# Rework of the ordered tail of the down projections and the hand-over into the next norm: one more K block in the ordered part, split weights kept in slots and in spare norm storage, a deeper activation-pair pool

A Trainium2 kernel in Tile, reviewed for correctness before it was run.

## The reference

~~~python
import jax, jax.numpy as jnp
from jax import lax
import numpy as np
D_MODEL = 2048
BATCH = 1
SEQ = 256
DEPTH = 1
RET_HEADS = 8
RET_QK_DIM = 128
RET_V_DIM = 256
RET_CHUNK = 128
RET_ROPE_BASE = 10000.0
SWA_Q_HEADS = 32
SWA_KV_HEADS = 8
SWA_HEAD_DIM = 64
SWA_WINDOW = 128
SWA_BLOCK = 128
D_FF = 5632
NORM_EPS = 1e-6
NEG_INF = -1e30
RET_QK_W = RET_HEADS * RET_QK_DIM
RET_V_W = RET_HEADS * RET_V_DIM
SWA_Q_W = SWA_Q_HEADS * SWA_HEAD_DIM
SWA_KV_W = SWA_KV_HEADS * SWA_HEAD_DIM
IN_SIZES = [RET_QK_W, RET_QK_W, RET_V_W, RET_V_W, SWA_Q_W, SWA_KV_W, SWA_KV_W, D_MODEL, D_MODEL]
IN_WIDTH = sum(IN_SIZES)
IN_SPLITS = [int(v) for v in np.cumsum(IN_SIZES)[:-1]]
N_MOD = 9
kernel_name = 'hybrid_retention_swa_macaron_adaln'
def rms_norm(x, gain):
    xf = x.astype(jnp.float32)
    y = xf * lax.rsqrt(jnp.mean(xf * xf, axis=-1, keepdims=True) + NORM_EPS)
    return (y * gain.astype(jnp.float32)).astype(x.dtype)
def modulate(h, shift, scale):
    return h * (1.0 + scale[:, None, :]) + shift[:, None, :]
def swiglu(h, w_gu, w_down):
    gate, up = jnp.split(h @ w_gu, 2, axis=-1)
    return (jax.nn.silu(gate) * up) @ w_down
def rotary(t, pos):
    half = t.shape[-1] // 2
    inv_freq = 1.0 / (RET_ROPE_BASE ** (jnp.arange(half, dtype=jnp.float32) / half))
    ang = pos[:, None] * inv_freq[None, :]
    cos = jnp.cos(ang)[None, :, None, :]
    sin = jnp.sin(ang)[None, :, None, :]
    t1, t2 = t[..., :half], t[..., half:]
    return jnp.concatenate([t1 * cos - t2 * sin, t2 * cos + t1 * sin], axis=-1)
def retention_chunkwise(q, k, v):
    b, s, h, dk = q.shape
    dv = v.shape[-1]
    C = RET_CHUNK
    n = s // C
    log_gamma = jnp.log(1.0 - 2.0 ** (-5.0 - jnp.arange(h, dtype=jnp.float32)))
    idx = jnp.arange(C, dtype=jnp.float32)
    diff = idx[:, None] - idx[None, :]
    intra_decay = jnp.where(diff[None] >= 0,
                            jnp.exp(log_gamma[:, None, None] * jnp.maximum(diff, 0.0)[None]), 0.0)
    k = k * (dk ** -0.5)
    qc = q.reshape(b, n, C, h, dk)
    kc = k.reshape(b, n, C, h, dk)
    vc = v.reshape(b, n, C, h, dv)
    scores = jnp.einsum('bnqhd,bnkhd->bnhqk', qc, kc) * intra_decay[None, None]
    intra = jnp.einsum('bnhqk,bnkhe->bnqhe', scores, vc)
    k_decay = jnp.exp(log_gamma[None, :] * (C - 1.0 - idx[:, None]))
    chunk_kv = jnp.einsum('bnkhd,kh,bnkhe->nbhde', kc, k_decay, vc)
    chunk_decay = jnp.exp(log_gamma * C)[None, :, None, None]
    def step(state, kv):
        return chunk_decay * state + kv, state
    _, prev = lax.scan(step, jnp.zeros((b, h, dk, dv), jnp.float32), chunk_kv)
    q_decay = jnp.exp(log_gamma[None, :] * (idx[:, None] + 1.0))
    cross = jnp.einsum('bnqhd,nbhde->bnqhe', qc, prev) * q_decay[None, None, :, :, None]
    return (intra + cross).reshape(b, s, h, dv)
def swa_with_sinks(q, k, v, sinks):
    b, s, hq, d = q.shape
    hkv = k.shape[2]
    g = hq // hkv
    L = SWA_BLOCK
    n = s // L
    qb = q.reshape(b, n, L, hkv, g, d)
    def band(t):
        tp = jnp.pad(t, ((0, 0), (L, 0), (0, 0), (0, 0)))
        prev = tp[:, :s].reshape(b, n, L, hkv, d)
        cur = t.reshape(b, n, L, hkv, d)
        return jnp.concatenate([prev, cur], axis=2)
    kb, vb = band(k), band(v)
    logits = jnp.einsum('bnqhgd,bnkhd->bnhgqk', qb, kb).astype(jnp.float32) * (d ** -0.5)
    iq = jnp.arange(L)[:, None]
    ik = jnp.arange(2 * L)[None, :]
    rel = iq + L - ik
    blk = jnp.arange(n)[:, None, None]
    valid = (rel >= 0)[None] & (rel < SWA_WINDOW)[None] & (blk * L - L + ik[None] >= 0)
    logits = jnp.where(valid[None, :, None, None], logits, NEG_INF)
    sink = jnp.broadcast_to(sinks.reshape(hkv, g).astype(jnp.float32)[None, None, :, :, None, None],
                            logits.shape[:-1] + (1,))
    probs = jax.nn.softmax(jnp.concatenate([logits, sink], axis=-1), axis=-1)[..., :-1]
    out = jnp.einsum('bnhgqk,bnkhd->bnqhgd', probs.astype(v.dtype), vb)
    return out.reshape(b, s, hq * d)
def token_mixing(h, w_in, w_ret_branch, w_swa_branch, w_out, sinks):
    b, s, _ = h.shape
    rq, rk, rv, rg, sq, sk, sv, gl_ret, gl_swa = jnp.split(h @ w_in, IN_SPLITS, axis=-1)
    pos = jnp.arange(s, dtype=jnp.float32)
    rq = rotary(rq.reshape(b, s, RET_HEADS, RET_QK_DIM).astype(jnp.float32), pos)
    rk = rotary(rk.reshape(b, s, RET_HEADS, RET_QK_DIM).astype(jnp.float32), pos)
    rv = rv.reshape(b, s, RET_HEADS, RET_V_DIM).astype(jnp.float32)
    ro = retention_chunkwise(rq, rk, rv)
    ro = ro * lax.rsqrt(jnp.mean(ro * ro, axis=-1, keepdims=True) + NORM_EPS)
    ro = (jax.nn.silu(rg.astype(jnp.float32)) * ro.reshape(b, s, RET_V_W)).astype(h.dtype)
    y_ret = ro @ w_ret_branch
    so = swa_with_sinks(sq.reshape(b, s, SWA_Q_HEADS, SWA_HEAD_DIM),
                        sk.reshape(b, s, SWA_KV_HEADS, SWA_HEAD_DIM),
                        sv.reshape(b, s, SWA_KV_HEADS, SWA_HEAD_DIM), sinks)
    y_swa = so @ w_swa_branch
    merged = jax.nn.sigmoid(gl_ret) * y_ret + jax.nn.sigmoid(gl_swa) * y_swa
    return merged @ w_out
def setup_inputs(seed: int = 0) -> dict:
    key = jax.random.key(seed)
    ks = jax.random.split(key, 18)
    f32 = jnp.float32
    D = D_MODEL
    def nrm(k, shape, scale):
        return jax.random.normal(k, shape, f32) * scale
    return {
        'x': nrm(ks[0], (BATCH, SEQ, D), 1.0),
        'c': nrm(ks[1], (BATCH, D), 1.0),
        'w_ada': nrm(ks[2], (DEPTH, D, N_MOD * D), 0.5 * D ** -0.5),
        'b_ada': nrm(ks[3], (DEPTH, N_MOD * D), 0.01),
        'norm_ffn1': 1.0 + nrm(ks[4], (DEPTH, D), 0.02),
        'w_ffn1_gu': nrm(ks[5], (DEPTH, D, 2 * D_FF), D ** -0.5),
        'w_ffn1_down': nrm(ks[6], (DEPTH, D_FF, D), D_FF ** -0.5),
        'norm_mix': 1.0 + nrm(ks[7], (DEPTH, D), 0.02),
        'w_in': nrm(ks[8], (DEPTH, D, IN_WIDTH), D ** -0.5),
        'w_ret_branch': nrm(ks[9], (DEPTH, RET_V_W, D), RET_V_W ** -0.5),
        'w_swa_branch': nrm(ks[10], (DEPTH, SWA_Q_W, D), SWA_Q_W ** -0.5),
        'w_out': nrm(ks[11], (DEPTH, D, D), D ** -0.5),
        'sinks': nrm(ks[12], (DEPTH, SWA_Q_HEADS), 1.0),
        'norm_ffn2': 1.0 + nrm(ks[13], (DEPTH, D), 0.02),
        'w_ffn2_gu': nrm(ks[14], (DEPTH, D, 2 * D_FF), D ** -0.5),
        'w_ffn2_down': nrm(ks[15], (DEPTH, D_FF, D), D_FF ** -0.5),
        'norm_final': 1.0 + nrm(ks[16], (D,), 0.02),
    }
def reference(x, c, w_ada, b_ada, norm_ffn1, w_ffn1_gu, w_ffn1_down, norm_mix, w_in,
              w_ret_branch, w_swa_branch, w_out, sinks, norm_ffn2, w_ffn2_gu, w_ffn2_down,
              norm_final):
    b = x.shape[0]
    c_act = jax.nn.silu(c)
    for l in range(DEPTH):
        mod = (c_act @ w_ada[l] + b_ada[l]).reshape(b, N_MOD, D_MODEL)
        h = modulate(rms_norm(x, norm_ffn1[l]), mod[:, 0], mod[:, 1])
        x = x + 0.5 * mod[:, 2][:, None, :] * swiglu(h, w_ffn1_gu[l], w_ffn1_down[l])
        h = modulate(rms_norm(x, norm_mix[l]), mod[:, 3], mod[:, 4])
        x = x + mod[:, 5][:, None, :] * token_mixing(h, w_in[l], w_ret_branch[l], w_swa_branch[l],
                                                      w_out[l], sinks[l])
        h = modulate(rms_norm(x, norm_ffn2[l]), mod[:, 6], mod[:, 7])
        x = x + 0.5 * mod[:, 8][:, None, :] * swiglu(h, w_ffn2_gu[l], w_ffn2_down[l])
    return rms_norm(x, norm_final)
_drawn_inputs = setup_inputs
def setup_inputs(seed=0):
    import zlib
    import numpy as np
    out = dict(_drawn_inputs(seed))
    spreads = {}
    factors = {'b_ada': 6.85,
     'norm_ffn1': 8.0,
     'norm_mix': 8.0,
     'sinks': 64.0,
     'norm_ffn2': 21.86,
     'norm_final': 8.57}
    for name, (base, spread) in spreads.items():
        noise = np.random.default_rng([zlib.crc32(name.encode()), seed]).standard_normal(out[name].shape)
        drawn = base * np.exp(spread * noise) if base else spread * noise
        out[name] = __import__('jax').numpy.asarray(drawn.astype(out[name].dtype))
    for name, factor in factors.items():
        out[name] = (out[name] * factor).astype(out[name].dtype)
    return out
~~~

## The kernel before

This version passed the check below.

Parts that the change does not touch are left out, as marked.

~~~python
from contextlib import ExitStack
import numpy as np
import concourse.bass as bass
import concourse.tile as tile
from concourse import mybir
from concourse._compat import with_exitstack
F32 = mybir.dt.float32
F32R = mybir.dt.float32r
U16 = mybir.dt.uint16
AF = mybir.ActivationFunctionType
ALU = mybir.AluOpType
AX = mybir.AxisListType
PSUM = bass.MemoryType.PSUM
P = 128
S = 256
D = 2048
DFF = 5632
NT = S // P
KD = D // P
KF = DFF // P
CH = 512
KB = 4
EPS = 1e-6
RAWS = 4
EARLY = 6
RH, RDK, RDV = 8, 128, 256
QH, KVH, HD = 32, 8, 64
O_RQ, O_RK, O_RV, O_RG = 0, 1024, 2048, 4096
O_SQ, O_SK, O_SV, O_GR, O_GS = 6144, 8192, 8704, 9216, 11264
C_ID = 0
C_COS = C_ID + P
C_SIN = C_COS + NT * 64
C_MASK = C_SIN + NT * 64
C_DEC = C_MASK + 3 * P
C_END = C_DEC + RH * 2 * P
def constants():
# ... lines 37 to 43 left out
    causal = np.where(i[None, :] <= i[:, None], 0.0, -1e30).astype(f)
    before = np.where(i[None, :] > i[:, None], 0.0, -1e30).astype(f)
    lg = np.log(1.0 - 2.0 ** (-5.0 - np.arange(RH, dtype=np.float64)))
    dq = i[None, :] - i[:, None]
# ... lines 48 to 52 left out
    return np.ascontiguousarray(
        np.concatenate(
            [
# ... lines 56 to 58 left out
                causal,
                before,
                causal,
                dec.reshape(P, -1),
# ... lines 63 to 65 left out
    )
@with_exitstack
def layer_kernel(
    ctx: ExitStack,
    tc: tile.TileContext,
    x,
    c,
    w_ada,
    b_ada,
    norm_ffn1,
    w_ffn1_gu,
    w_ffn1_down,
    norm_mix,
    w_in,
    w_ret_branch,
    w_swa_branch,
    w_out,
    sinks,
    norm_ffn2,
    w_ffn2_gu,
    w_ffn2_down,
    norm_final,
    consts,
    out,
):
    nc = tc.nc
    ctx.enter_context(tc.manual_schedule(engines={mybir.EngineType.SP}))
    b_ada = b_ada[0]
    one = ctx.enter_context(tc.tile_pool(name="one", bufs=1))
    raws = ctx.enter_context(tc.tile_pool(name="raws", bufs=RAWS))
    wsp = ctx.enter_context(tc.tile_pool(name="wsp", bufs=3))
    asp = ctx.enter_context(tc.tile_pool(name="asp", bufs=2))
    slots = ctx.enter_context(tc.tile_pool(name="slots", bufs=4))
    tmp = ctx.enter_context(tc.tile_pool(name="tmp", bufs=5))
    two = ctx.enter_context(tc.tile_pool(name="two", bufs=2))
    psa = ctx.enter_context(tc.tile_pool(name="psa", bufs=4, space=PSUM))
    psm = ctx.enter_context(tc.tile_pool(name="psm", bufs=2, space=PSUM))
    psd = ctx.enter_context(tc.tile_pool(name="psd", bufs=2, space=PSUM))
    uid = [0]
    def nm(s):
        uid[0] += 1
        return f"{s}_{uid[0]}"
    def acc_bank():
        return psa.tile([P, CH], F32, tag="acc", name=nm("pa"))
    def bank():
        return psm.tile([P, CH], F32, tag="ps", name=nm("ps"))
    def side_bank():
        return psd.tile([P, CH], F32, tag="pd", name=nm("pd"))
    def t512():
        return tmp.tile([P, CH], F32, tag="t512", name=nm("t"))
    def a512():
        return t512()
    def slot():
        return slots.tile([P, KD * S], F32, tag="slot", name=nm("slot"))
    def small(n, tag):
        return two.tile([P, n], F32, tag=tag, name=nm(tag))
    small_c = one.tile([P, C_DEC], F32, tag="small_c", name="small_c")
    ident = small_c[:, C_ID : C_ID + P]
    c_row = one.tile([P, D], F32, tag="row", name="c_row")[0:1, :]
    nc.sync.dma_start(c_row, c)
    b_rows = b_ada.rearrange("(k p) -> k p", p=P)
    rows = t512()
    def small_loads():
# ... lines 129 to 135 left out
    x_sb = one.tile([P, NT, D], F32, tag="x", name="x_sb")
    eps = one.tile([P, 1], F32, tag="eps", name="eps")
# ... lines 138 to 140 left out
    sink_b = one.tile([P, QH], F32, tag="sink", name="sink_b")
    cact = one.tile([P, D], F32, tag="cact", name="cact")
    for j in range(D // CH):
        pt = acc_bank()
        nc.tensor.matmul(pt, ones, c_row[:, j * CH : (j + 1) * CH], start=True, stop=True)
        nc.scalar.activation(cact[:, j * CH : (j + 1) * CH], pt, AF.Silu)
    gains = one.tile([P, 3, KD], F32, tag="gains", name="gains")
    bcols = one.tile([P, 9, KD], F32, tag="bcols", name="bcols")
# ... lines 149 to 161 left out
    modc = one.tile([P, 9, KD], F32, tag="modc", name="modc")
    AQ = 4
# ... lines 164 to 180 left out
    def ada_sums():
        return two.tile([P, KD, AQ], F32, tag="sums", name=nm("sums"))
# ... lines 183 to 188 left out
    def raw_row():
        raw = raws.tile([P, KB, CH], F32, tag="raw", name=nm("raw"))
        return raw.rearrange("p k n -> p (k n)")
    def two_rows():
        both = slot()
        turn = [both[:, :D], both[:, D:]]
        def place():
            turn.append(turn.pop(0))
            return turn[-1]
        return place
    def conditioning(outputs, place, ahead, behind):
        tiles = [(m, k) for m, _, _ in outputs for k in range(KD)]
        held = {}
        step = 0
        for m, gain, row in outputs:
            sums = ada_sums()
            for k in range(KD):
                for q in range(AQ):
                    for i in range(step // AQ, min((step + ahead) // AQ + 1, len(tiles))):
                        if i not in held:
                            held[i] = place()
                            ada_load(*tiles[i], held[i])
                    if behind is not None and step < 2 * AQ:
                        with tc.issue_after(behind.ins):
                            ada_pass(k, held[step // AQ], sums, q)
                    else:
                        ada_pass(k, held[step // AQ], sums, q)
                    step += 1
                    if k == KD - 1 and q == AQ - 1:
                        ada_end(m, slice(0, KD), sums, gain)
# ... lines 219 to 227 left out
    def gate_row():
        return one.tile([P, D], F32, tag="row", name=nm("row"))
    gate_d = [tc.dram_tile([D], F32, name=f"gate_d{i}") for i in range(3)]
    def gate_load(row, m):
        nc.gpsimd.dma_start(row, gate_d[m // 3][None, :].broadcast_to([P, D]))
    pace = {"steps": iter(()), "rate": 0.0, "due": 0.0, "behind": None}
    def set_pace(outputs, halves, place, ahead):
        assert next(pace["steps"], None) is None
        pace["steps"] = conditioning(outputs, place, ahead, pace["behind"])
        pace["rate"] = len(outputs) * KD * AQ / halves
        pace["due"] = 0.0
    def tick():
        pace["due"] += pace["rate"]
        while pace["due"] >= 1.0:
            pace["due"] -= 1.0
            next(pace["steps"], None)
    side = []
    def step():
        while side:
            try:
# ... lines 248 to 251 left out
    def load(w, kb, c0):
        raw = raws.tile([P, KB, CH], F32, tag="raw", name=nm("raw"))
        nc.sync.dma_start(
            raw,
            w[kb * KB * P : (kb + 1) * KB * P, c0 : c0 + CH].rearrange(
                "(k p) n -> p k n", p=P
            ),
        )
        return raw
    def products(banks, ah, al, wh, wl, starts, ends, halves=range(NT)):
        n = ah.shape[1]
        for j in range(n):
            first, last = starts and j == 0, ends and j == n - 1
            for t in halves:
                ts = slice(t * P, (t + 1) * P)
                ps = banks[t]
                nc.tensor.matmul(ps, ah[:, j, ts], wh[:, j, :], start=first, stop=False)
                nc.tensor.matmul(ps, al[:, j, ts], wh[:, j, :], start=False, stop=False)
                nc.tensor.matmul(ps, ah[:, j, ts], wl[:, j, :], start=False, stop=last)
    def split(pool, tag, src, n, hi_engine="act"):
        k = src.shape[1]
        hi = pool.tile([P, 2, n], F32R, tag=tag + "h", name=nm(tag + "h"))[:, :k, :]
        lo = pool.tile([P, 2, n], F32R, tag=tag + "l", name=nm(tag + "l"))[:, :k, :]
        nc.scalar.copy(hi, src)
        nc.vector.tensor_sub(lo, src, hi.bitcast(F32))
        return hi, lo
    def pair_tile():
        return asp.tile([P, 2, CH], F32, tag="a", name=nm("a"))
    class Held:
        def __init__(self):
            self.hi = one.tile([P, KD, S], F32R, tag="hh", name=nm("hh"))
            self.lo = one.tile([P, KD, S], F32R, tag="hl", name=nm("hl"))
        def pair(self, k2):
            return self.hi[:, 2 * k2 : 2 * k2 + 2, :], self.lo[:, 2 * k2 : 2 * k2 + 2, :]
    class Whole:
        def __init__(self, tiles):
            self.tiles = tiles
        def pair(self, k2, home=None):
            t = self.tiles[k2 * 2 // KD]
            j = (2 * k2) % KD
            v = t.rearrange("p (k s) -> p k s", s=S)[:, j : j + 2, :]
            if home is None:
                home = pair_tile()
            hi, lo = (
                home[:, i].rearrange("p (k s) -> p k s", k=2).bitcast(F32R) for i in range(2)
            )
            nc.scalar.copy(hi, v)
            nc.vector.tensor_sub(lo, v, hi.bitcast(F32))
            return hi, lo
    def gemm_part(act, w, col0s, banks, kb, KT):
        pairs = [act.pair(kb * 2 + h) for h in range(2)]
        for i, c0 in enumerate(col0s):
            raw = load(w, kb, c0)
            for h in range(2):
                wh, wl = split(wsp, "w", raw[:, 2 * h : 2 * h + 2, :], CH)
                ah, al = pairs[h]
                products(
                    banks[i], ah, al, wh, wl, kb + h == 0, kb * KB + 2 * h + 2 == KT
                )
                tick()
    def gemm(act, w, col0s, KT=KD):
        banks = [[acc_bank() for _ in range(NT)] for _ in col0s]
        for kb in range(KT // KB):
            gemm_part(act, w, col0s, banks, kb, KT)
            step()
        return banks
    def home_tile():
        return slots.tile([P, 2, KD * P], F32R, tag="slot", name=nm("home"))
    def weight(w, kb, c0, home=None):
        raw = load(w, kb, c0)
        def part(h):
            src = raw[:, 2 * h : 2 * h + 2, :]
            if home is None:
                return split(wsp, "w", src, CH)
            hi, lo = (
                home[:, i].rearrange("p (k n) -> p k n", n=CH)[:, 2 * h : 2 * h + 2, :]
                for i in range(2)
            )
            nc.scalar.copy(hi, src)
            nc.vector.tensor_sub(lo, src, hi.bitcast(F32))
            return hi, lo
        return part
    def transpose_to(dest, src_of, n, ps=None):
        ps = ps or bank()
        for j in range(n):
            nc.tensor.transpose(ps[:, j * P : (j + 1) * P], src_of(j), ident)
        nc.any.tensor_copy(dest, ps[:, : n * P])
    def words(t):
        return t.bitcast(U16).rearrange("p (n i) -> p n i", i=2)
    def turn_by_dma(dest, src):
        both = pair_tile()
        planes = both[:, 0].bitcast(U16).rearrange("p (i n) -> p i n", i=2)
        turned = both[:, 1].bitcast(U16).rearrange("p (i k s) -> p i k s", i=2, k=KB)
        def apart():
            for i in range(2):
                nc.scalar.copy(planes[:, i, :], words(src)[:, :, i])
        def turn():
            for i in range(2):
                nc.sync.dma_start_transpose(turned[:, i], planes[:, i, :])
        into = dest.bitcast(U16).rearrange("p k (s i) -> p k s i", i=2)
        def together():
            for i in range(2):
                nc.any.tensor_copy(into[:, :, :, i], turned[:, i])
        return apart, turn, together
    def rsqrt(v, n):
        r = small(n, f"rs{n}")
        q = small(n, f"rq{n}")
        nc.scalar.activation(r, v, AF.Sqrt)
        nc.vector.reciprocal(r, r)
# ... lines 361 to 367 left out
    def square_sum(dest, src):
        nc.scalar.activation(side_bank(), src, AF.Square, accum_out=dest)
    def root_table():
        nc.scalar.activation(small(1, "root"), eps, AF.Sqrt)
    def inv_rms(ssq, t):
# ... lines 373 to 391 left out
        return r
    def modulated(held, k, src, m_shift, act=False):
        h = t512()[:, :S]
        scale = modc[:, m_shift + 1, k : k + 1]
        shift = modc[:, m_shift, k : k + 1]
        if act:
            nc.scalar.activation(h, src, AF.Identity, bias=shift, scale=scale)
        else:
            nc.vector.tensor_scalar(
                out=h, in0=src, scalar1=scale, scalar2=shift, op0=ALU.mult, op1=ALU.add
            )
        nc.scalar.copy(held.hi[:, k, :], h)
        nc.vector.tensor_sub(held.lo[:, k, :], h, held.hi[:, k, :].bitcast(F32))
    def normed(t, r, kb):
        xn = t512()
# ... lines 407 to 415 left out
    def modulated4(t, kb, ps, m_shift, on_act):
        h = t512()
        for j in range(KB):
# ... lines 419 to 422 left out
            if j < on_act:
                nc.scalar.activation(h[:, js], ps[:, js], AF.Identity, bias=shift, scale=scale)
            else:
                nc.vector.tensor_scalar(
                    out=h[:, js], in0=ps[:, js], scalar1=scale, scalar2=shift,
                    op0=ALU.mult, op1=ALU.add,
                )
        return h
    def to_held(held, t, kb, h):
        h4 = h.rearrange("p (k s) -> p k s", s=P)
        ks, ts = slice(kb * KB, (kb + 1) * KB), slice(t * P, (t + 1) * P)
        nc.scalar.copy(held.hi[:, ks, ts], h4)
        return nc.vector.tensor_sub(held.lo[:, ks, ts], h4, held.hi[:, ks, ts].bitcast(F32))
    def add_gated(bank, t, c0, gate, ssq):
        y = t512()
        xs = x_sb[:, t, c0 : c0 + CH]
        nc.vector.tensor_mul(y, bank, gate[:, c0 : c0 + CH])
        nc.vector.tensor_add(xs, xs, y)
        ci = c0 // CH
        square_sum(ssq[:, t * 4 + ci : t * 4 + ci + 1], xs)
    def later(work):
# ... lines 444 to 448 left out
        m1()
    def swiglu_up(banks_g, banks_u, tiles, ci, parts=None, by_dma=False):
        k0 = ci * KB
        dest = tiles[k0 // KD].rearrange("p (k s) -> p k s", s=S)
        kk = k0 % KD
        work = []
        for t in range(NT):
            s = t512()
            g, u = banks_g[t], banks_u[t]
            if parts is not None:
                nc.vector.tensor_add(s, g, parts[0][t])
                nc.vector.tensor_add(parts[1][t], u, parts[1][t])
                g, u = s, parts[1][t]
            nc.scalar.activation(s, g, AF.Silu)
            nc.vector.tensor_mul(s, s, u)
            if by_dma:
                work.append(turn_by_dma(dest[:, kk : kk + KB, t * P : (t + 1) * P], s))
                continue
            transpose_to(
                dest[:, kk : kk + KB, t * P : (t + 1) * P],
                lambda j: s[:, j * P : (j + 1) * P],
                KB,
            )
        if work:
            side.append(later(work))
    def ffn_up(held, w, tiles, first, bg=None, turned=()):
        for ci in range(first, DFF // CH):
            bg = bg or gemm(held, w, [ci * CH])[0]
            bu = gemm(held, w, [DFF + ci * CH])[0]
            swiglu_up(bg, bu, tiles, ci, by_dma=ci in turned)
            bg = None
    ORDERED = {mybir.EngineType.PE, mybir.EngineType.DVE, mybir.EngineType.Activation}
    def down_product(act, w, gate, KT, before, after):
        ssq = small(NT * 4, "ssq")
        banks = gemm(act, w, [0, CH], KT=KT)
        for i in range(2):
            for t in range(NT):
                add_gated(banks[i][t], t, i * CH, gate, ssq)
        c0s = [2 * CH, 3 * CH]
        banks = [[acc_bank() for _ in range(NT)] for _ in c0s]
        nb = KT // KB
        for kb in range(nb - 3):
            gemm_part(act, w, c0s, banks, kb, KT)
        with tc.manual_schedule(engines=ORDERED):
            a, b = nb - 2, nb - 1
            home = home_tile().rearrange("p i (h n) -> p (i h) n", h=2)
            pairs, late = {}, {}
            for kb in (a - 1, a, b):
                wt = weight(w, kb, c0s[0])
                pairs[kb] = []
                for h in range(2):
                    place = None
                    if kb >= a:
                        place = home[:, (kb - a) * 2 + h].rearrange("p (i n) -> p i n", i=2)
                    pairs[kb].append(act.pair(kb * 2 + h, place))
                    products(
                        banks[0], *pairs[kb][h], *wt(h), kb + h == 0, kb == b and h == 1
                    )
                n = kb + 1 if kb < b else a - 1
                wt = weight(w, n, c0s[1], None if n < a else home_tile())
                late[n] = [(n, h, wt(h)) for h in range(2)]
            steps = [step for kb in (a - 1, a, b) for step in late[kb]]
            def last(t, which):
                for kb, h, (wh, wl) in which:
                    products(
                        banks[1], *pairs[kb][h], wh, wl, kb + h == 0, kb == b and h == 1, [t]
                    )
            last(0, steps)
            before()
            root_table()
            for t in range(NT):
                add_gated(banks[0][t], t, c0s[0], gate, ssq)
            after(
                ssq,
                lambda t: add_gated(banks[1][t], t, c0s[1], gate, ssq),
                [lambda i=i: last(1, steps[i : i + 1]) for i in range(6)],
            )
    def into_norm(m_shift, w, c0):
        held = Held()
        nb = KD // KB
        banks = []
        parts = {}
        def before():
            wt = weight(w, 0, c0, home_tile())
            for h in range(2):
                parts[0, h] = wt(h)
        def after(ssq, add, tail):
            def head(t, kb, hs=range(2)):
                for h in hs:
                    k2 = kb * 2 + h
                    products(
                        banks, *held.pair(k2), *parts[kb, h], k2 == 0, 2 * k2 + 2 == KD, t
                    )
            def mods(t, kb, on_act=2):
                return modulated4(t, kb, ps[t * 4 + kb], m_shift, on_act)
            def keep(t, kb, h):
                return to_held(held, t, kb, h)
            def norms(t, r, *kbs):
                for kb in kbs:
                    xn[t * 4 + kb] = normed(t, r, kb)
            def turn(n, psum=bank):
                ps[n] = turned(xn[n], psum)
            xn, ps = {}, {}
            w1 = weight(w, 1, c0)
            parts[1, 0] = w1(0)
            add(0)
            w2 = weight(w, 2, c0)
            r = inv_rms(ssq, 0)
            norms(0, r, 0, 1)
            for f in tail[:4]:
                f()
            turn(0)
            tail[4]()
            turn(1)
            parts[1, 1] = w1(1)
            keep(0, 0, mods(0, 0))
            norms(0, r, 2, 3)
            h = mods(0, 1, 3)
            tail[5]()
            turn(2)
            add(1)
            keep(0, 1, h)
            h = mods(0, 2)
            r = inv_rms(ssq, 1)
            norms(1, r, 0, 1)
            keep(0, 2, h)
            banks.extend(acc_bank() for _ in range(NT))
            head([0], 0)
            head([0], 1, [0])
            turn(4)
            head([0], 1, [1])
            keep(1, 0, mods(1, 0))
            norms(1, r, 2)
            turn(5)
            head([1], 0, [0])
            turn(3, side_bank)
            keep(1, 1, mods(1, 1))
            parts[2, 0] = w2(0)
            head([1], 0, [1])
            turn(6)
            head([1], 1)
            norms(1, r, 3)
            keep(1, 2, mods(1, 2))
            keep(0, 3, mods(0, 3))
            turn(7)
            parts[2, 1] = w2(1)
            head([0, 1], 2)
            pace["behind"] = keep(1, 3, mods(1, 3))
            w3 = weight(w, 3, c0)
            for h in range(2):
                parts[3, h] = w3(h)
            head([0, 1], 3)
        return held, banks, before, after
    gu, dn = w_ffn1_gu[0], w_ffn1_down[0]
    held = Held()
    part = [slot() for _ in range(3)]
    tiles = [slot(), part[0]]
    ring = [tiles[0][:, :D], tiles[0][:, D:]]
    def part_of(n):
        at = (n % 4) * NT * CH
        return [part[n // 4][:, at + t * CH : at + (t + 1) * CH] for t in range(NT)]
    early = [ada_sums() for _ in range(2)]
    passes = 2
    rows_of = {}
    def place(m, k):
        if k < 1:
            rows_of[m, k] = raw_row()
        else:
            ring.append(ring.pop(0))
            rows_of[m, k] = ring[-1]
        ada_load(m, k, rows_of[m, k], 2 if k < 2 else 1)
    place(1, 0)
    for t in range(NT):
        nc.sync.dma_start(x_sb[:, t, :], x[0, t * P : (t + 1) * P, :])
    small_loads()
    place(0, 0)
    place(1, 1)
    place(0, 1)
    columns_in()
    def group(ks):
        for k in ks:
            for m in (1, 0):
                if (m, k) not in rows_of:
# ... lines 632 to 634 left out
                if ks[0] == 0:
                    ada_end(m, slice(k, k + 1), early[m], 0 if m else None, passes)
                yield
        if ks[0] > 0:
            for m in (1, 0):
                ada_end(m, slice(ks[0], ks[-1] + 1), early[m], 0 if m else None, passes)
        for k in ks:
            ps = bank()
            for t in range(NT):
                xn = t512()[:, :P]
                nc.scalar.mul(xn, x_sb[:, t, k * P : (k + 1) * P], r[t])
                nc.tensor.transpose(ps[:, t * P : (t + 1) * P], xn, ident)
            modulated(held, k, ps[:, :S], 0, act=True)
    ssq = small(NT * 4, "ssq")
    for t in range(NT):
# ... lines 650 to 655 left out
    groups = [range(a, b) for a, b in zip(bounds, bounds[1:])]
    banks, moved = {}, set()
    chunks = list(range(2 * EARLY))
    def load_blocks(n, ks):
        raw = raws.tile([P, KB, CH], F32, tag="raw", name=nm("raw"))
        c0 = (n % 2) * DFF + (n // 2) * CH
        nc.sync.dma_start(
            raw[:, : len(ks), :],
            gu[ks[0] * P : (ks[-1] + 1) * P, c0 : c0 + CH].rearrange("(k p) n -> p k n", p=P),
        )
        return raw
    def visit(n, ks, raw, ends, step=2):
        starts = n not in banks
        if starts:
            banks[n] = [acc_bank() for _ in range(NT)]
        for a in range(0, len(ks), step):
            b = min(a + step, len(ks))
            hl = slice(ks[a], ks[a] + b - a)
            wh, wl = split(wsp, "w", raw[:, a:b, :], CH)
            products(
                banks[n],
                held.hi[:, hl, :],
                held.lo[:, hl, :],
                wh,
                wl,
# ... lines 681 to 683 left out
    def to_parts(n):
        for p, b in zip(part_of(n), banks.pop(n)):
            if n in moved:
                nc.vector.tensor_add(p, p, b)
            else:
                nc.scalar.copy(p, b)
        moved.add(n)
    for _ in group(groups[0]):
        pass
    for g, ks in enumerate(groups):
        final = g == len(groups) - 1
        order = chunks if g % 2 == 0 else chunks[::-1]
        coming = iter(()) if final else group(groups[g + 1])
        due = 0 if final else 2 * len(groups[g + 1])
        stay = () if final else order[-2:]
        for i, n in enumerate(order):
            visit(n, ks, load_blocks(n, ks), n not in stay)
            last = len(order) - 2
            for _ in range((i + 1) * due // last - i * due // last if i < last else i == last):
                next(coming, None)
            if n in stay:
                continue
            if not final:
                to_parts(n)
            elif n % 2:
                swiglu_up(
                    banks.pop(n - 1), banks.pop(n), tiles, n // 2, (part_of(n - 1), part_of(n))
                )
    gate = gate_row()
    tiles.append(slot())
    place = two_rows()
    set_pace([(2, None, 0.5), (4, 1, None), (3, None, None)], 154, place, AQ)
    ffn_up(held, gu, tiles, EARLY, turned=range(EARLY, DFF // CH - 1))
    gate_load(gate, 2)
    wi = w_in[0]
    held, head, *calls = into_norm(3, wi, O_SK)
    down_product(Whole(tiles), dn, gate, KF, *calls)
    dec = one.tile([P, D], F32, tag="row", name="dec")
    nc.gpsimd.dma_start(dec, consts[:, C_DEC:])
    set_pace([(7, 2, None), (6, None, None), (5, None, 1.0)], 262, raw_row, 2)
    def in_chunk(c0):
        return gemm(held, wi, [c0])[0]
    nc.gpsimd.dma_start(small_c[:, C_COS:], consts[:, C_COS:C_DEC])
    nc.gpsimd.dma_start(sink_b, sinks.broadcast_to([P, QH]))
    kvs = slot()
    skt = kvs[:, : KVH * S].rearrange("p (h s) -> p h s", h=KVH)
    sv = kvs[:, KVH * S : KVH * S + NT * CH].rearrange("p (t n) -> p t n", t=NT)
    b = head
    for t in range(NT):
        for g in range(2):
            kd = t512()
            nc.vector.tensor_copy(
                kd.rearrange("p (h a d) -> p h a d", h=4, a=2),
                b[t][:, g * 256 : (g + 1) * 256]
                .rearrange("p (h d) -> p h d", h=4)[:, :, None, :]
                .broadcast_to([P, 4, 2, HD]),
            )
            transpose_to(
                skt[:, g * 4 : g * 4 + 4, t * P : (t + 1) * P],
                lambda j: kd[:, j * P : (j + 1) * P],
                4,
            )
    b = in_chunk(O_SV)
    for t in range(NT):
        nc.any.tensor_copy(sv[:, t, :], b[t])
    qo = slot().rearrange("p (k s) -> p k s", s=S)
    mask = small_c[:, C_MASK : C_MASK + 3 * P]
    def window_weights(pair):
        kv = pair // 2
        lg = pair_tile()[:, :, : 3 * P]
        both = [side_bank() for _ in range(2)]
        halves = [slice(i * HD, (i + 1) * HD) for i in range(2)]
        with tc.high_priority(offset=300):
# ... lines 757 to 792 left out
        for t in range(2):
            for i in range(2):
                seg = lg[:, i, :P] if t == 0 else lg[:, i, P:]
                z = 2 * t + i
                nc.scalar.activation(
# ... lines 798 to 801 left out
        for t in range(2):
            for i in range(2):
                seg = lg[:, i, :P] if t == 0 else lg[:, i, P:]
                z = 2 * t + i
                nc.vector.tensor_scalar(
# ... lines 807 to 809 left out
    def window_values(pair, lg):
        kv = pair // 2
        prs = []
        for i in range(2):
            pr = a512()
            transpose_to(
                pr[:, : 3 * P], lambda j: lg[:, i, j * P : (j + 1) * P], 3, bank()
            )
            prs.append(pr)
# ... lines 819 to 835 left out
        nc.any.tensor_copy(qo[:, pair, :], po[:, :S])
    before = []
    def window(pair):
        lg = window_weights(pair)
        yield
        if before:
            window_values(*before.pop())
        before.append((pair, lg))
        if pair == QH // 2 - 1:
            yield
            window_values(*before.pop())
        yield
    for ci in range(4):
        b = in_chunk(O_SQ + ci * CH)
        for t in range(NT):
            u = t512()
            nc.any.tensor_copy(u, b[t])
            transpose_to(
                qo[:, ci * 4 : ci * 4 + 4, t * P : (t + 1) * P],
                lambda j: u[:, j * P : (j + 1) * P],
                4,
            )
        side += [window(pair) for pair in range(ci * 4, ci * 4 + 4)]
    qk = slot().rearrange("p (a h s) -> p a h s", a=2, h=RH)
    for a, off in ((0, O_RQ), (1, O_RK)):
        for ci in range(2):
            b = in_chunk(off + ci * CH)
            for t in range(NT):
# ... lines 864 to 883 left out
                transpose_to(
                    qk[:, a, ci * 4 : ci * 4 + 4, t * P : (t + 1) * P],
                    lambda j: u[:, j * P : (j + 1) * P],
                    4,
                )
    vo = slot().rearrange("p (t n) -> p t n", t=NT)
    def retention(h):
        ps = side_bank()
        nc.tensor.matmul(
            ps[:, :S], qk[:, 1, h, :P], qk[:, 0, h, :], start=True, stop=True
# ... lines 894 to 902 left out
        hv = slice(h * RDV, (h + 1) * RDV)
        po = side_bank()
        nc.tensor.matmul(po[:, :RDV], sc[:, :P], vo[:, 0, hv], start=True, stop=True)
        nc.tensor.matmul(po[:, RDV:], sc[:, P:S], vo[:, 0, hv], start=True, stop=False)
# ... lines 907 to 945 left out
    while side:
        step()
    rot = slot().rearrange("p (k s) -> p k s", s=S)
    for ci in range(4):
        b = in_chunk(O_RG + ci * CH)
        for t in range(NT):
            u = t512()
            nc.scalar.activation(u, b[t], AF.Silu)
            nc.vector.tensor_mul(u, u, vo[:, t, ci * CH : (ci + 1) * CH])
            transpose_to(
                rot[:, ci * 4 : ci * 4 + 4, t * P : (t + 1) * P],
                lambda j: u[:, j * P : (j + 1) * P],
                4,
            )
    gate = gate_row()
    mt = slot().rearrange("p (k s) -> p k s", s=S)
    a_ret = Whole([rot.rearrange("p k s -> p (k s)")])
    a_swa = Whole([qo.rearrange("p k s -> p (k s)")])
    for p in range(2):
        sg = first if p == 0 else gates(p)
        c0s = [(2 * p + i) * CH for i in range(2)]
        for g, a, w in ((1, a_swa, w_swa_branch), (0, a_ret, w_ret_branch)):
            banks = gemm(a, w[0], c0s)
            for i in range(2):
                for t in range(NT):
                    nc.vector.tensor_mul(sg[:, g, i, t, :], sg[:, g, i, t, :], banks[i][t])
        for i in range(2):
            for t in range(NT):
                m = sg[:, 0, i, t, :]
                nc.vector.tensor_add(m, m, sg[:, 1, i, t, :])
                k0 = (2 * p + i) * KB
                transpose_to(
                    mt[:, k0 : k0 + KB, t * P : (t + 1) * P],
                    lambda j: m[:, j * P : (j + 1) * P],
                    KB,
                )
    gate_load(gate, 5)
    a_m = Whole([mt.rearrange("p k s -> p (k s)")])
    held, head, *calls = into_norm(6, w_ffn2_gu[0], 0)
    down_product(a_m, w_out[0], gate, KD, *calls)
    gate = gate_row()
    tiles = [slot() for _ in range(3)]
    set_pace([(8, None, 0.5)], 160, raw_row, 2)
    ffn_up(held, w_ffn2_gu[0], tiles, 0, head, range(DFF // CH - 1))
    gf = one.tile([P, KD * S], F32, tag="hh", name="gf")[:, :D]
    nc.gpsimd.dma_start(gf, norm_final[None, :].broadcast_to([P, D]))
    gate_load(gate, 8)
    def final(ssq, add, tail):
        for t in range(NT):
            o = [t512() for _ in range(4)]
            def scaled(ci):
                cs = slice(ci * CH, (ci + 1) * CH)
                nc.vector.tensor_mul(o[ci], x_sb[:, t, cs], gf[:, cs])
            for ci in range(3):
                scaled(ci)
            add(t)
            if t == 0:
                for f in tail:
                    f()
            scaled(3)
            r = inv_rms(ssq, t)
            for ci in range(4):
                if ci != 1:
                    nc.vector.tensor_scalar(
                        out=o[ci], in0=o[ci], scalar1=r, scalar2=None, op0=ALU.mult
                    )
                else:
                    nc.scalar.mul(o[ci], o[ci], r)
                queue = nc.scalar if ci % 2 else nc.sync
                queue.dma_start(out[0, t * P : (t + 1) * P, ci * CH : (ci + 1) * CH], o[ci])
    down_product(Whole(tiles), w_ffn2_down[0], gate, KF, lambda: None, final)
_INS = [
    "x",
    "c",
    "w_ada",
    "b_ada",
    "norm_ffn1",
    "w_ffn1_gu",
    "w_ffn1_down",
    "norm_mix",
    "w_in",
    "w_ret_branch",
    "w_swa_branch",
    "w_out",
    "sinks",
    "norm_ffn2",
    "w_ffn2_gu",
    "w_ffn2_down",
    "norm_final",
]
_OUTS = [((1, S, D), "float32")]
def kernel(**inputs):
    import numpy as _np
    import concourse.bacc as _bacc
    import concourse.tile as _tile
    from concourse import mybir as _mybir
    from concourse.bass_utils import run_bass_kernel_spmd as _run
    nc = _bacc.Bacc("TRN2", target_bir_lowering=False, num_devices=1, dynamic_dma_scratch_size=4096)
    arrays, args = {}, []
    given = {n: inputs[n] for n in _INS}
    given["consts"] = constants()
    given["w_ada"] = _np.asarray(given["w_ada"])[0].T
    for name, v in given.items():
        a = _np.ascontiguousarray(v)
        arrays[f"in_{name}_dram"] = a
        args.append(
            nc.dram_tensor(
# ... lines 1053 to 1055 left out
    for i, (shape, dtype) in enumerate(_OUTS):
        dt = _mybir.dt.from_np(_np.dtype(dtype))
        args.append(nc.dram_tensor(f"out_{i}_dram", shape, dt, kind="ExternalOutput").ap())
# ... lines 1059 to 1064 left out
~~~

## The change

The tail of each down projection runs PE, DVE and Activation in program order, so that the last products of token tile 1 can cover the residual add, norm and transposes of tile 0. The change puts four K blocks instead of three into that tail, which gives eight deferred product steps to interleave instead of six. Split weights for the extra block go into the upper half of the next norm's `Held` tiles, which is still empty. The next GEMM's weight blocks 1 to 3 go into `slots` homes as those fall free, and the interleaving of transposes, modulation and head products is rewritten to keep PE busy.

~~~diff
--- before.py
+++ after.py
@@ -93,9 +93,9 @@
     b_ada = b_ada[0]
     one = ctx.enter_context(tc.tile_pool(name="one", bufs=1))
     raws = ctx.enter_context(tc.tile_pool(name="raws", bufs=RAWS))
     wsp = ctx.enter_context(tc.tile_pool(name="wsp", bufs=3))
-    asp = ctx.enter_context(tc.tile_pool(name="asp", bufs=2))
+    asp = ctx.enter_context(tc.tile_pool(name="asp", bufs=4))
     slots = ctx.enter_context(tc.tile_pool(name="slots", bufs=4))
     tmp = ctx.enter_context(tc.tile_pool(name="tmp", bufs=5))
     two = ctx.enter_context(tc.tile_pool(name="two", bufs=2))
     psa = ctx.enter_context(tc.tile_pool(name="psa", bufs=4, space=PSUM))
@@ -316,18 +316,19 @@
             step()
         return banks
     def home_tile():
         return slots.tile([P, 2, KD * P], F32R, tag="slot", name=nm("home"))
+    def home_views():
+        return views_of(home_tile())
+    def views_of(home):
+        return [home[:, i].rearrange("p (k n) -> p k n", n=CH) for i in range(2)]
     def weight(w, kb, c0, home=None):
         raw = load(w, kb, c0)
         def part(h):
             src = raw[:, 2 * h : 2 * h + 2, :]
             if home is None:
                 return split(wsp, "w", src, CH)
-            hi, lo = (
-                home[:, i].rearrange("p (k n) -> p k n", n=CH)[:, 2 * h : 2 * h + 2, :]
-                for i in range(2)
-            )
+            hi, lo = (home[i][:, 2 * h : 2 * h + 2, :] for i in range(2))
             nc.scalar.copy(hi, src)
             nc.vector.tensor_sub(lo, src, hi.bitcast(F32))
             return hi, lo
         return part
@@ -477,24 +478,29 @@
             bu = gemm(held, w, [DFF + ci * CH])[0]
             swiglu_up(bg, bu, tiles, ci, by_dma=ci in turned)
             bg = None
     ORDERED = {mybir.EngineType.PE, mybir.EngineType.DVE, mybir.EngineType.Activation}
-    def down_product(act, w, gate, KT, before, after):
+    def spare_of(held):
+        return [
+            t[:, KD // 2 :, :].rearrange("p (k a) s -> p k (a s)", a=2)
+            for t in (held.hi, held.lo)
+        ]
+    def down_product(act, w, gate, KT, spare, before, after):
         ssq = small(NT * 4, "ssq")
         banks = gemm(act, w, [0, CH], KT=KT)
         for i in range(2):
             for t in range(NT):
                 add_gated(banks[i][t], t, i * CH, gate, ssq)
         c0s = [2 * CH, 3 * CH]
         banks = [[acc_bank() for _ in range(NT)] for _ in c0s]
         nb = KT // KB
-        for kb in range(nb - 3):
+        for kb in range(nb - 4):
             gemm_part(act, w, c0s, banks, kb, KT)
         with tc.manual_schedule(engines=ORDERED):
             a, b = nb - 2, nb - 1
             home = home_tile().rearrange("p i (h n) -> p (i h) n", h=2)
             pairs, late = {}, {}
-            for kb in (a - 1, a, b):
+            for kb in (a - 2, a - 1, a, b):
                 wt = weight(w, kb, c0s[0])
                 pairs[kb] = []
                 for h in range(2):
                     place = None
@@ -503,12 +509,14 @@
                     pairs[kb].append(act.pair(kb * 2 + h, place))
                     products(
                         banks[0], *pairs[kb][h], *wt(h), kb + h == 0, kb == b and h == 1
                     )
-                n = kb + 1 if kb < b else a - 1
-                wt = weight(w, n, c0s[1], None if n < a else home_tile())
+                n = {a - 2: a - 2, a - 1: a, a: b, b: a - 1}[kb]
+                wt = weight(
+                    w, n, c0s[1], spare if n == a - 2 else None if n < a else home_views()
+                )
                 late[n] = [(n, h, wt(h)) for h in range(2)]
-            steps = [step for kb in (a - 1, a, b) for step in late[kb]]
+            steps = [step for kb in (a - 2, a, a - 1, b) for step in late[kb]]
             def last(t, which):
                 for kb, h, (wh, wl) in which:
                     products(
                         banks[1], *pairs[kb][h], wh, wl, kb + h == 0, kb == b and h == 1, [t]
@@ -520,17 +528,17 @@
                 add_gated(banks[0][t], t, c0s[0], gate, ssq)
             after(
                 ssq,
                 lambda t: add_gated(banks[1][t], t, c0s[1], gate, ssq),
-                [lambda i=i: last(1, steps[i : i + 1]) for i in range(6)],
+                [lambda i=i: last(1, steps[i : i + 1]) for i in range(8)],
             )
     def into_norm(m_shift, w, c0):
         held = Held()
         nb = KD // KB
         banks = []
         parts = {}
         def before():
-            wt = weight(w, 0, c0, home_tile())
+            wt = weight(w, 0, c0, home_views())
             for h in range(2):
                 parts[0, h] = wt(h)
         def after(ssq, add, tail):
             def head(t, kb, hs=range(2)):
@@ -547,58 +555,67 @@
                 for kb in kbs:
                     xn[t * 4 + kb] = normed(t, r, kb)
             def turn(n, psum=bank):
                 ps[n] = turned(xn[n], psum)
+            def split_part(kb, wt, h):
+                parts[kb, h] = wt(h)
             xn, ps = {}, {}
-            w1 = weight(w, 1, c0)
-            parts[1, 0] = w1(0)
             add(0)
-            w2 = weight(w, 2, c0)
             r = inv_rms(ssq, 0)
             norms(0, r, 0, 1)
             for f in tail[:4]:
                 f()
+            w1 = weight(w, 1, c0, home_views())
             turn(0)
             tail[4]()
+            h = mods(0, 0)
             turn(1)
-            parts[1, 1] = w1(1)
-            keep(0, 0, mods(0, 0))
+            tail[5]()
+            keep(0, 0, h)
+            h = mods(0, 1)
             norms(0, r, 2, 3)
-            h = mods(0, 1, 3)
-            tail[5]()
+            split_part(1, w1, 0)
             turn(2)
+            tail[6]()
+            keep(0, 1, h)
+            split_part(1, w1, 1)
+            tail[7]()
+            w2 = weight(w, 2, c0, home_views())
+            w3 = weight(w, 3, c0, home_views())
+            h = mods(0, 2)
+            turn(3, side_bank)
+            banks.extend(acc_bank() for _ in range(NT))
+            head([0], 0)
             add(1)
-            keep(0, 1, h)
-            h = mods(0, 2)
+            keep(0, 2, h)
+            split_part(2, w2, 0)
+            h = mods(0, 3)
             r = inv_rms(ssq, 1)
             norms(1, r, 0, 1)
-            keep(0, 2, h)
-            banks.extend(acc_bank() for _ in range(NT))
-            head([0], 0)
-            head([0], 1, [0])
+            keep(0, 3, h)
+            head([0], 1)
             turn(4)
-            head([0], 1, [1])
-            keep(1, 0, mods(1, 0))
-            norms(1, r, 2)
+            split_part(2, w2, 1)
+            h = mods(1, 0)
+            head([0], 2)
             turn(5)
-            head([1], 0, [0])
-            turn(3, side_bank)
-            keep(1, 1, mods(1, 1))
-            parts[2, 0] = w2(0)
-            head([1], 0, [1])
+            keep(1, 0, h)
+            split_part(3, w3, 0)
+            h = mods(1, 1)
+            norms(1, r, 2, 3)
+            split_part(3, w3, 1)
+            head([0], 3)
             turn(6)
+            keep(1, 1, h)
+            h = mods(1, 2)
+            head([1], 0)
+            turn(7)
+            keep(1, 2, h)
+            h = mods(1, 3)
             head([1], 1)
-            norms(1, r, 3)
-            keep(1, 2, mods(1, 2))
-            keep(0, 3, mods(0, 3))
-            turn(7)
-            parts[2, 1] = w2(1)
-            head([0, 1], 2)
-            pace["behind"] = keep(1, 3, mods(1, 3))
-            w3 = weight(w, 3, c0)
-            for h in range(2):
-                parts[3, h] = w3(h)
-            head([0, 1], 3)
+            pace["behind"] = keep(1, 3, h)
+            head([1], 2)
+            head([1], 3)
         return held, banks, before, after
     gu, dn = w_ffn1_gu[0], w_ffn1_down[0]
     held = Held()
     part = [slot() for _ in range(3)]
@@ -716,9 +733,9 @@
     ffn_up(held, gu, tiles, EARLY, turned=range(EARLY, DFF // CH - 1))
     gate_load(gate, 2)
     wi = w_in[0]
     held, head, *calls = into_norm(3, wi, O_SK)
-    down_product(Whole(tiles), dn, gate, KF, *calls)
+    down_product(Whole(tiles), dn, gate, KF, spare_of(held), *calls)
     dec = one.tile([P, D], F32, tag="row", name="dec")
     nc.gpsimd.dma_start(dec, consts[:, C_DEC:])
     set_pace([(7, 2, None), (6, None, None), (5, None, 1.0)], 262, raw_row, 2)
     def in_chunk(c0):
@@ -981,14 +998,15 @@
                 )
     gate_load(gate, 5)
     a_m = Whole([mt.rearrange("p k s -> p (k s)")])
     held, head, *calls = into_norm(6, w_ffn2_gu[0], 0)
-    down_product(a_m, w_out[0], gate, KD, *calls)
+    down_product(a_m, w_out[0], gate, KD, spare_of(held), *calls)
     gate = gate_row()
     tiles = [slot() for _ in range(3)]
     set_pace([(8, None, 0.5)], 160, raw_row, 2)
     ffn_up(held, w_ffn2_gu[0], tiles, 0, head, range(DFF // CH - 1))
     gf = one.tile([P, KD * S], F32, tag="hh", name="gf")[:, :D]
+    spare = one.tile([P, 2, KD * P], F32R, tag="hl", name="spare")
     nc.gpsimd.dma_start(gf, norm_final[None, :].broadcast_to([P, D]))
     gate_load(gate, 8)
     def final(ssq, add, tail):
         for t in range(NT):
@@ -1012,9 +1030,11 @@
                 else:
                     nc.scalar.mul(o[ci], o[ci], r)
                 queue = nc.scalar if ci % 2 else nc.sync
                 queue.dma_start(out[0, t * P : (t + 1) * P, ci * CH : (ci + 1) * CH], o[ci])
-    down_product(Whole(tiles), w_ffn2_down[0], gate, KF, lambda: None, final)
+    down_product(
+        Whole(tiles), w_ffn2_down[0], gate, KF, views_of(spare), lambda: None, final
+    )
 _INS = [
     "x",
     "c",
     "w_ada",
~~~

## The check

The check is the build for the chip, then a run in the instruction-level simulator with its race detector on. The run must end, and the outputs must be finite and agree with the reference within bounds. The ways it can end:

A. it passes
B. a data race: two accesses to the same memory (SBUF, PSUM or DRAM) that nothing orders, a PSUM bank conflict among them
C. a semaphore race: a wait that different increments can meet, or an increment or clear that is not ordered with a wait and can change what the wait sees
D. deadlock or hang: instructions wait on each other for ever, whether the build finds the cycle, the simulator stops, or the run times out
E. NaN or inf turns up in an output or on the way
F. wrong values: finite, but they differ from the reference by more than the check allows
G. a read of memory that was never written or still holds another tile's data, or an access out of bounds
H. the build refuses the kernel: no space, an operand or instruction that the hardware rules do not allow, or a check of the builder such as low-precision accumulation
I. the chip stops the program with an error

## The review, before the run

**Least trusted place: the pacing of the conditioning steps.** `tick()` is called only in `gemm_part`, once per half block. The first pace is `set_pace([(2, None, 0.5), (4, 1, None), (3, None, None)], 154, place, AQ)`. That is 3·16·4 = 192 steps spread over 154 ticks, a rate of 1.2468.

Ticks before the first norm hand-over:
- `ffn_up` from `EARLY` = 6 runs 5 chunks × 2 GEMMs × 8 = 80.
- `gemm(act, w, [0, CH], KT=KT)` runs 11 blocks × 2 columns × 2 halves = 44.
- The second column pair ran `range(nb - 3)` = 8 blocks × 4 = 32. It now runs `range(nb - 4)` = 7 × 4 = 28.

The total was 156, two above 154. It is now 152. The ordered section calls `products` directly and never `tick()`. So floor(152 · 192/154) = 189 steps are traced, and three are missing: m = 3, k = 15, q = 1 to 3. The last one carries `ada_end(3, …)`, which fills `modc[:, 3, :]`. `modulated4` with `m_shift` = 3 reads that column as its shift inside `after`.

Two consequences are possible:
- The next `set_pace` begins with `assert next(pace["steps"], None) is None`. The generator still has steps, so the assertion fires while the kernel is being built if `conditioning` yields a non-None value. Its `yield` is in left-out lines.
- If the yield is bare, the assertion is vacuous. It traces step 190 and drops the rest. `modc[:, 3, :]` is then never written, and its NaN enters every modulated tile. Step 190, traced after the ordered section, is also one more use of the `two_rows` slot and may keep it alive longer, which would squeeze the four slots.

The explicit `is None` suggests the assertion was meant to work.

**Other paces.** The second phase has 25 chunks × 8 + 64 branch ticks = 264 before `gate_load(gate, 5)`, against 262. The third has 21 × 8 = 168 against 160. Neither deadline moves.

**SBUF space.** `asp` grows by 8 KiB per partition. The sum is roughly `one` 70 KB, `raws` 32768, `wsp` 24576, `asp` 16384, `slots` 65536, `tmp` 10240 and about 1.5 KB of small tiles, near 221.5 KB. The Trainium skill's SBUF page gives 224 KiB active. With `dynamic_dma_scratch_size=4096`, 225280 bytes remain, so it should fit with a few KB to spare.

**Slots in the ordered part, if conditioning had finished.** The homes are first written for n = a (in trip a−1), then the pair home, then n = b (both in trip a). The freed `tiles[0]`, `tiles[1]` and row slot cover them. `before()` takes `tiles[2]` after the last pair. `w1` takes the a-weights' slot after `tail[:4]`. `w2` and `w3` take the pair home and the b-weights after `tail[7]`. That is exactly four slots with no cycle.

**asp and wsp.** Blocks a−2 and a−1 hold four pair tiles, matching `bufs=4`. `late[a-1]` holds two of three `wsp` slots until `tail[5]`, and the new `after` no longer splits into `wsp`.

**Spare in `Held`.** `t[:, KD // 2 :, :]` regroups to [128, 4, 512]. Its readers are `last(0, …)`, `tail[0]` and `tail[1]`. The first overwrite is `keep(0, 2, h)`, later and tracked by tile dependences. The final layer's `spare` on tag `hl` has the right size.

**Accumulation flags.** Steps run a−2, a, a−1, b. For `KD`, a−2 = 0, so `start` falls on the first product. `stop` falls on b, h = 1 in all cases.

**PSUM.** `turn(2)`, `turn(4)` to `turn(7)` each follow the `mods` that frees their bank. `turn(3, side_bank)` leaves one side bank for `square_sum`. The head banks reuse `banks[0]`, already drained.

**tmp.** At most about three `t512` tiles are live at once across `xn` and `h`, below five.

**Numerics.** Only the order of sums changes, and in `mods(0, 1)` one block's modulation moves from Activation to DVE.

Chances: A 6%, B 2%, C 1%, D 7%, E 18%, F 3%, G 13%, H 49%, I 1%.

Forecast: H.

## The result

The version read memory that it had not written, or went out of bounds.

~~~text
RuntimeError: Attempt to read data for sbuf tensor modc_112 (id: 16) accessed memory that's uninitialized
~~~

## The repair

A later version passed the same check. Against the failing version:

~~~diff
--- before.py
+++ after.py
@@ -723,19 +723,19 @@
             if not final:
                 to_parts(n)
             elif n % 2:
                 swiglu_up(
                     banks.pop(n - 1), banks.pop(n), tiles, n // 2, (part_of(n - 1), part_of(n))
                 )
     gate = gate_row()
     tiles.append(slot())
     place = two_rows()
-    set_pace([(2, None, 0.5), (4, 1, None), (3, None, None)], 154, place, AQ)
+    set_pace([(2, None, 0.5), (4, 1, None), (3, None, None)], 150, place, AQ)
     ffn_up(held, gu, tiles, EARLY, turned=range(EARLY, DFF // CH - 1))
     gate_load(gate, 2)
     wi = w_in[0]
     held, head, *calls = into_norm(3, wi, O_SK)
     down_product(Whole(tiles), dn, gate, KF, spare_of(held), *calls)
     dec = one.tile([P, D], F32, tag="row", name="dec")
     nc.gpsimd.dma_start(dec, consts[:, C_DEC:])
     set_pace([(7, 2, None), (6, None, None), (5, None, 1.0)], 262, raw_row, 2)
     def in_chunk(c0):
~~~

## Why

**The fault.** The change shortens the ticking part of the first down projection but leaves its pace at 154. The conditioning work is traced lazily: `tick()` adds `pace["rate"]` and calls `next(pace["steps"], None)` once per whole step due. In the printed code `tick()` is called only in `gemm_part`. The ordered section calls `products` directly and ticks nothing.

**The arithmetic.** `set_pace([(2, None, 0.5), (4, 1, None), (3, None, None)], 154, place, AQ)` asks for 3 · 16 · 4 = 192 steps. The ticks that follow are:
- `ffn_up` from `EARLY` = 6: 5 chunks × 2 GEMMs × 8 = 80.
- `gemm(act, w, [0, CH], KT=KT)` with 11 K blocks: 11 × 2 × 2 = 44.
- the second column pair: `range(nb - 3)` gave 8 × 4 = 32, and `range(nb - 4)` gives 7 × 4 = 28.

Before the change this made 156 ticks, two more than needed. After it there are 152, and 152 · 192/154 is about 189.5, so 189 steps are traced. The missing three are m = 3, k = 15, q = 1 to 3. `ada_end` for m = 3 runs only under `if k == KD - 1 and q == AQ - 1`, so it is not emitted.

**How the message comes about.** `into_norm(3, wi, O_SK)` then modulates with `m_shift` = 3, which uses scale row 4 and shift row 3 of `modc`. Row 4 was finished with the second output, at step 128. Row 3 has no writer. The simulator stops at a read of `modc_112` that it calls uninitialized.

**Why the build did not stop it.** The second `set_pace` holds `assert next(pace["steps"], None) is None`. Since the run reached the simulator, this assertion held. Steps were still left, so the call must have returned None from a live generator, as a bare `yield` does. It traced one more step, and the line after it replaced the generator. Row 3's remaining steps were dropped. The `yield` itself lies in left-out lines, so this is inferred from the result.

**The repair.** It changes one number, 154 to 150. The rate becomes 1.28, so 192 steps fall due at about tick 150 of 152. That lies in the last `gemm_part` block before the ordered section. `ada_end` for row 3 is then traced ahead of its readers, and Tile orders the write before the reads. This cures the fault; nothing is silenced. The assertion is unchanged and would still not notice an unfinished generator.

**Unrelated lines.** The repaired version keeps all the rest of the change and passes: the `asp` depth, `home_views` and `views_of`, `spare_of`, the new step order and the rewritten `after`.

**Not settled.** The message names the tensor, not the row or the reading instruction. Row 3 follows from the code. Nor is it shown where the scheduler placed the one late step that the assertion traced.

## On a chip

Yes, by the code: no instruction ever computes `modc[:, 3, :]`, so on a chip the modulation would add whatever bytes that SBUF row held, and the mixing input and the output would be wrong. That no error would be raised there is likely, but nothing shown tells what a chip does with such a read.

## The review in hindsight

The review found the cause with the right numbers: 156 ticks down to 152, 189 steps of 192, and row 3 of `modc` without its `ada_end`. It then chose the wrong letter, H at 49% against G at 13%.

The step that went wrong is "The explicit `is None` suggests the assertion was meant to work." That argues from purpose. `next(gen, None)` returns None both from an exhausted generator and from a bare `yield`, so the assertion proves nothing if the yield is bare. The line itself is left out, and not seeing it is no fault. But the other generators in view, `group` and `window`, use bare `yield`, and `tick` throws the returned value away. That made the vacuous reading the likelier one.

In that branch the review wrote "its NaN enters every modulated tile" and gave E more weight than G. A tile row with no writer at all is a never-written read, which is G's own wording, and the read comes before any NaN can spread.

## What to carry to other kernels

When background work is paced by counted ticks, recount the ticks whenever a loop that ticks changes its trip count, and compare the total with the constant the pace was set for. Here four ticks lost against a margin of two left a tile row with no writer. A check of the form `next(gen, None) is None` does not prove that a generator is exhausted if the generator may yield None; test with a distinct sentinel. For every part of a tile that lazily traced code writes, confirm that the write that completes that part is traced before its first reader.
